# A change to a kernel

A Trainium2 kernel in Tile. Each change is traced through the code before it is run; then its result is given, and at the end why.

## The inputs

From the reference program:

~~~python
D_MODEL = 2048
BATCH = 1
SEQ = 256
DEPTH = 1
GRID_W = 64
CTX_LEN = 256
GLA_HEADS = 4
GLA_DK = 128
GLA_DV = 256
GLA_KEY_WIDTH = GLA_HEADS * GLA_DK
GLA_VAL_WIDTH = GLA_HEADS * GLA_DV
GATE_RANK = 16
GATE_TAU = 16.0
CHUNK = 64
FOURIER_GROUPS = 4
FOURIER_GROUP_DIM = 256
FOURIER_WIDTH = FOURIER_GROUPS * FOURIER_GROUP_DIM
N_BRANCHES = 2
D_FF = 4 * D_MODEL
N_MOD = 6
EPS = 1e-6
POS_TEMP = 10000.0
IN_SPLIT_WIDTHS = (GLA_KEY_WIDTH, GLA_KEY_WIDTH, GLA_VAL_WIDTH, GLA_VAL_WIDTH,
                   GATE_RANK, GATE_RANK, FOURIER_WIDTH, N_BRANCHES * D_MODEL)
IN_WIDTH = (2 * GLA_KEY_WIDTH + 2 * GLA_VAL_WIDTH + 2 * GATE_RANK
            + FOURIER_WIDTH + N_BRANCHES * D_MODEL)
HEAD_DIM = 128
D_MIX = D_MODEL
W_A = 6 * HEAD_DIM
W_B = 6 * HEAD_DIM
N_POOL_GROUPS = 4
POOL_WINDOWS = (2, 4, 8, 16)
G_C = HEAD_DIM
W_C = N_POOL_GROUPS * G_C
D_IN_TOT = 3 * W_A + 2 * W_B + W_C
K_SHORT = 3
K_CONFORMER = 31
K_FFN = 3
D_FF_2 = 5632
RMS_EPS = 1e-6
def setup_inputs(seed=0):
    out = dict(first_inputs(seed))
    for name, value in second_inputs(seed + 1).items():
        if name != "x":
            out[name + "_2"] = value
    return out
def setup_inputs(seed=0):
    import zlib
    import numpy as np
    out = dict(_drawn_inputs(seed))
    spreads = {}
    factors = {'ctx': 3.048,
     'c_ctx': 4.659,
     'norm1_g': 2.803,
     'b_lr_f': 7.175,
     'b_lr_b': 8.0,
     'gla_norm_g': 7.379,
     'conv_b_bias_2': 5.937,
     'ln_b_bias_2': 8.0,
     'conv_ffn_bias_2': 6.973,
     'norm2_g': 4.602}
    for name, (base, spread) in spreads.items():
        noise = np.random.default_rng([zlib.crc32(name.encode()), seed]).standard_normal(out[name].shape)
        drawn = base * np.exp(spread * noise) if base else spread * noise
        out[name] = __import__('jax').numpy.asarray(drawn.astype(out[name].dtype))
    for name, factor in factors.items():
        out[name] = (out[name] * factor).astype(out[name].dtype)
    return out
~~~

## The kernel

This version passes the check below. Parts that the changes do not touch are left out, as marked.

~~~python
from collections import deque
from contextlib import ExitStack
import numpy as np
import concourse.bass as bass
import concourse.tile as tile
from concourse import mybir
F32 = mybir.dt.float32
F32R = mybir.dt.float32r
I32 = mybir.dt.int32
AF = mybir.ActivationFunctionType
ALU = mybir.AluOpType
PSUM = bass.MemoryType.PSUM
P = 128
D = 2048
T = 256
KT = D // P
H = 4
DK = 128
DV = 256
RANK = 16
CH = 64
FG = 4
D_FF = 8192
D_FF2 = 5632
W_A = 768
N_MLP = D_FF // P
# ... lines 27 to 32 stand in the diff
    ("norm1_g", 16), ("norm2_g", 16), ("final_norm_g", 16), ("norm_mix_pre_2", 16),
    ("norm_mix_post_2", 16), ("norm_ffn_pre_2", 16), ("norm_ffn_post_2", 16),
    ("b_mod", 96), ("b_lr_f", 4), ("b_lr_b", 4), ("gla_norm_g", 2),
    ("conv_a_w_2", 18), ("conv_b_w_2", 186), ("conv_b_bias_2", 6), ("ln_b_gain_2", 6),
    ("ln_b_bias_2", 6), ("pool_scale_2", 4), ("conv_ffn_w_2", 264), ("conv_ffn_bias_2", 88),
]:
    VEC[_name] = (_off, _cnt)
    _off += _cnt
NV = _off
class Builder:
    def __init__(self, tc, I, out, dbg=None):
        self.tc, self.nc, self.I, self.out = tc, tc.nc, I, out
        self.todo = deque()
        self.nxt = 32
        self.V, self.A, self.PE = tc.nc.vector, tc.nc.scalar, tc.nc.tensor
    def vec(self, name, i=0, n=1):
        o, c = VEC[name]
        return self.vecs[:, o + i : o + i + n]
    def tt(self, out, a, b, op):
        self.V.tensor_tensor(out=out, in0=a, in1=b, op=op)
    def stt(self, out, a, s, b, op0, op1):
        self.V.scalar_tensor_tensor(out=out, in0=a, scalar=s, in1=b, op0=op0, op1=op1)
    def act(self, out, in_, func, **kw):
# ... lines 56 to 63 stand in the diff
        hi = self.wp.tile([P, 1024], F32R, tag="hi", bufs=4, name="hi")
        lo = self.wp.tile([P, 1024], F32R, tag="lo", bufs=4, name="lo")
        self.act(hi[:, :n], raw[:, :n], AF.Copy)
        self.tt(lo[:, :n], raw[:, :n], hi[:, :n], ALU.subtract)
        return hi, lo
    def block(self, ps, hi, lo, c0, m, pk, start, stop):
        self.mm(ps[:m, :512], hi[:, c0 : c0 + m], pk, start, False)
        self.mm(ps[:m, :256], lo[:, c0 : c0 + m], pk[:, :256], False, stop)
    def linear(self, ps, src, kts, pack, start=True, stop=True, m=P):
        n = len(kts)
        per = 1024 // m
        pieces = -(-n // per)
        done = 0
        for pc in range(pieces):
            cnt = -(-(n - done) // (pieces - pc))
            hi, lo = self.split(src[:, done * m : (done + cnt) * m], cnt * m)
            for b in range(cnt):
                i = done + b
                self.block(ps, hi, lo, b * m, m, pack(kts[i]), start and i == 0, stop and i == n - 1)
            done += cnt
    def linear_k(self, dst, src, nt, kpp, pack):
        npc = src.shape[0]
        for pc in range(npc):
            hi, lo = self.split(src[pc], kpp * nt * P)
            for kk in range(kpp):
                kt = pc * kpp + kk
                for n in range(nt):
                    for banks, pk in zip(dst, pack):
                        self.block(banks[n], hi, lo, (kk * nt + n) * P, P, pk(kt),
                                   kt == 0, kt == npc * kpp - 1)
    def evac(self, out, ps, scale=None, m=P, w=256):
        t = self.tmp.tile([P, w], F32, tag="t", bufs=3, name="ev")
        if scale is None:
            self.act(t[:m], ps[:m, 256:512], AF.Copy)
            self.tt(out, ps[:m, :256], t[:m], ALU.add)
        else:
            if isinstance(scale, float):
                self.act(t[:m], ps[:m, 256:512], AF.Copy, scale=scale)
            else:
                self.act(t[:m], ps[:m, 256:512], AF.Identity, scale=scale)
            self.stt(out, ps[:m, :256], scale, t[:m], ALU.mult, ALU.add)
    def pack(self, pk, src):
        self.act(pk[:, :256], src, AF.Copy)
        self.tt(pk[:, 256:512], src, pk[:, :256], ALU.subtract)
    def pack_scaled(self, pk, src, s):
        self.act(pk[:, :256], src, AF.Identity, scale=s)
        self.stt(pk[:, 256:512], src, s, pk[:, :256].bitcast(F32), ALU.mult, ALU.subtract)
    def colsum(self, ps, col, sqs):
        n = len(sqs)
        for j in range(2):
            for i, s in enumerate(sqs):
                self.mm(ps[:, col + j : col + j + 1], s[:, j * P : (j + 1) * P], self.ones[:, 0:1],
                        i == 0, i == n - 1)
    def rs(self, ps, n, eps, w=2):
        s = self.tmp.tile([P, 8], F32, tag="rs", bufs=4, name="rs")
        self.act(s[:, :w], ps, AF.Sqrt, scale=1.0 / n, bias=self.eps[eps])
        r = self.tmp.tile([P, 8], F32, tag="rr", bufs=4, name="rr")
        self.V.reciprocal(out=r[:, :w], in_=s[:, :w])
        return r
    def bcast(self, out_ps, r, c0=0, n=2):
        for j in range(n):
            dg = self.tmp.tile([P, P], F32, tag="dg", bufs=2, name="dg")
            self.V.tensor_scalar(out=dg, in0=self.ident, scalar1=r[:, c0 + j : c0 + j + 1], scalar2=None,
                                 op0=ALU.mult)
            self.mm(out_ps[:, j * P : (j + 1) * P], self.ones, dg, True, True)
    def bcast_sb(self, r, name, c0=0):
        ps = self.bank("bc", "ms")
        self.bcast(ps, r, c0)
        rb = self.rbp.tile([P, T], F32, tag=name, bufs=1, name=name)
        self.act(rb, ps[:, :T], AF.Copy)
        return rb
    def mod_tile(self, ti):
        acc = self.macc
        for hf in range(2):
            raw = self.wp.tile([P, 1024], F32, tag="raw", bufs=5, name="wm")
            self.nc.sync.dma_start(raw, self.I["w_modt"][ti - 32, :, hf * 1024 : (hf + 1) * 1024])
            self.stt_acc(raw, raw, self.cb[:, hf * 1024 : (hf + 1) * 1024], acc[:, hf, ti - 32 : ti - 31])
    def stt_acc(self, out, a, b, acc):
        self.V.scalar_tensor_tensor(out=out, in0=a, scalar=1.0, in1=b, op0=ALU.mult, op1=ALU.mult,
                                    accum_out=acc)
    def mod_next(self, n, limit):
        for _ in range(n):
            if self.nxt < limit:
                self.mod_tile(self.nxt)
                self.nxt += 1
    def mod_finish(self, which):
        a = (which - 2) * 16
        dst = self.mod[:, which * 16 : which * 16 + 16]
        self.tt(dst, self.macc[:, 0, a : a + 16], self.macc[:, 1, a : a + 16], ALU.add)
        self.tt(dst, dst, self.vec("b_mod", which * 16, 16), ALU.add)
    def build(self):
        with ExitStack() as es:
            tc, nc = self.tc, self.nc
            self.wp = es.enter_context(tc.tile_pool(name="wp", bufs=1))
            self.cp = es.enter_context(tc.tile_pool(name="cp", bufs=1))
# ... lines 159 to 168 stand in the diff
                with pool("sp") as self.gp:
                    self.start(cbp)
                with pool("gl") as self.gp:
                    self.latent()
                with pool("fp") as self.gp:
                    self.fourier()
                with pool("mp") as self.gp:
                    self.merge()
                    self.out_proj()
                with pool("lp") as self.gp:
                    self.mlp()
            with pool("xp") as self.gp:
# ... lines 181 to 194 left out
    def tick(self, n=1):
        for _ in range(n):
            if self.todo:
                self.todo.popleft()()
    def consts(self):
        nc, I, cp = self.nc, self.I, self.cp
        self.vecs = cp.tile([P, NV], F32, name="vecs")
        self.ident = cp.tile([P, P], F32, name="ident")
        self.ones = cp.tile([P, P], F32, name="ones")
        self.cc = cp.tile([P, KT, 2], F32, name="cc")
# ... lines 205 to 210 left out
        nc.scalar.dma_start(self.ident, I["ident"])
        self.V.memset(self.ones, 1.0)
# ... lines 213 to 215 left out
        self.V.memset(e[:, 0:1], 1e-6)
        self.V.memset(e[:, 1:2], 1e-5)
# ... lines 218 to 221 left out
    def load_c(self, pool, src, name):
        t = pool.tile([P, D], F32, name=name)
        self.nc.scalar.dma_start(t, self.I[src].to_broadcast([P, D]))
        self.act(t, t, AF.Silu)
        return t
    def add_pos(self, x, kt, n):
        if kt < 8:
            xr = x.rearrange("p k (r c) -> p k r c", c=64)
            pr = self.posr[:, kt : kt + n, :]
            for k in range(n):
                self.tt(xr[:, k], xr[:, k], pr[:, k, :].unsqueeze(2).to_broadcast([P, 4, 64]), ALU.add)
        else:
            xr = x.rearrange("p k (r c) -> p k r c", c=64)
            for r in range(4):
                self.tt(xr[:, :, r, :], xr[:, :, r, :], self.posc[:, kt - 8 : kt - 8 + n, :], ALU.add)
# ... lines 237 to 243 left out
    def start(self, cbp):
        nc, I, V, gp = self.nc, self.I, self.V, self.gp
        self.act(self.cc, self.cc, AF.Silu)
        cpk = gp.tile([P, KT, 4], F32R, name="cpk")
        self.act(cpk[:, :, 0:2], self.cc, AF.Copy)
        self.tt(cpk[:, :, 2:4], self.cc, cpk[:, :, 0:2], ALU.subtract)
# ... lines 250 to 253 left out
        self.cb = self.load_c(cbp, "c", "cb")
        ccb = self.load_c(gp, "c_ctx", "ccb")
        ps = self.bank("st", "ms")
        for kt in range(KT):
# ... lines 258 to 260 left out
            sq = gp.tile([P, 512], F32, tag="sq5", bufs=2, name="sq")
            self.act(sq, xs[i][:, k, :], AF.Square)
            for j in range(4):
                self.mm(ps[:, j : j + 1], sq[:, j * P : (j + 1) * P], self.ones[:, 0:1],
                        kt == 0 and j == 0, kt == KT - 1 and j == 3)
        r1 = self.rs(ps[:, :4], D, 1e-6, 4)
        pb = self.bank("bc", "ms")
        self.bcast(pb, r1, n=4)
        rb = gp.tile([P, 512], F32, name="rb1")
        self.act(rb, pb, AF.Copy)
        qk = [self.unit([P, 2048], name=f"qkk{i}") for i in range(2)]
        self.qkk = lambda h: qk[h // 2][:, (h % 2) * 768 : (h % 2) * 768 + 768]
        self.lr, self.wlr = qk[0][:64, 1536:2048], qk[1][:64, 1536:2048]
        vt = [self.unit([P, 4, 512], name=f"v{i}") for i in range(2)]
        self.v = lambda tt, c0, c1: vt[c0 // 512][:, tt, c0 % 512 : (c1 - 1) % 512 + 1]
        hs, HL = {}, []
# ... lines 277 to 290 stand in the diff
                    raw = self.wp.tile([P, 1024], F32, tag="raw", bufs=5, name="wmn")
                    nc.sync.dma_start(raw, src)
                for kk in range(per):
                    kt = pc * per + kk
                    c0 = kk * w
                    if split:
                        self.mm(pr[:4, :w], cpk[:, kt, :], hi[:, c0 : c0 + w], kt == 0, False)
# ... lines 298 to 314 stand in the diff
            self.tt(s1[:, ks, :], sacc[:, 0, ks, :], sacc[:, 1, ks, :], ALU.add)
            for j in range(2):
                self.tt(s1[:, ks, j], s1[:, ks, j], self.vec("b_mod", k0, nk), ALU.add)
                self.tt(a1[:, ks, j], pt[:, : 2 * nk].rearrange("p (q j) -> p q j", j=2)[:, :, j],
                        self.vec("b_mod", 16 + k0, nk), ALU.add)
                self.stt(a1[:, ks, j], a1[:, ks, j], 1.0, self.vec("norm1_g", k0, nk), ALU.add, ALU.mult)
            for kt in range(k0, k0 + nk):
                if kt % 2 == 0:
                    ht = self.unit([P, 2, 1024], F32R, f"hs{kt}")
                    hs[kt], hs[kt + 1] = ht[:, 0, :], ht[:, 1, :]
                for j in range(2):
# ... lines 326 to 332 stand in the diff
                HL.append(t)
                for k in range(4):
                    self.act(t[:, k, :].rearrange("p (a t) -> p a t", a=2),
                             hs[i * 4 + k].rearrange("p (a t) -> p a t", a=2)[:, :, 256:512], AF.Copy)
        self.HL = lambda kt: HL[kt // 4][:, kt % 4, :]
        nc.scalar.dma_start(self.wlr[0:16], I["w_lr_f"])
        nc.scalar.dma_start(self.wlr[32:48], I["w_lr_b"])
    def mod_pack(self, hi, lo, src, a, s, rb):
        t = self.tmp.tile([P, T], F32, tag="mp", bufs=2, name="mp")
        self.stt(t, src, a, rb, ALU.mult, ALU.mult)
        self.act(hi, t, AF.Identity, bias=s)
        self.stt(lo, t, s, hi.bitcast(F32), ALU.add, ALU.subtract)
    def accumulate(self, out, ps, first):
        if first:
            self.act(out, ps, AF.Copy)
        else:
            self.tt(out, out, ps, ALU.add)
    def shared(self, gi, k0, nk, hs):
        I = self.I
        npp = 1024 // (nk * P)
        def three(ps, hi, lo, c0, m, i):
            pk = hs[k0 + i]
            wh, wl = hi[:, c0 : c0 + m], lo[:, c0 : c0 + m]
            self.mm(ps[:m], wh, pk[:, :512], i == 0, False)
            self.mm(ps[:m], wh, pk[:, 512:], False, False)
            self.mm(ps[:m], wl, pk[:, :512], False, i == nk - 1)
        for pc in range(4 // npp):
            hi, lo = self.split(I[f"w_k{gi}"][pc], 1024)
            for nn in range(npp):
                ps = self.bank("k")
# ... lines 363 to 373 stand in the diff
                hi, lo = self.split(I[f"w_v{gi}"][nh, pc], 1024)
                for kk in range(2):
                    i = pc * 2 + kk
                    pk = hs[k0 + i]
                    wh, wl = hi[:, kk * 512 : (kk + 1) * 512], lo[:, kk * 512 : (kk + 1) * 512]
                    for tt in range(4):
                        o = (tt % 2) * P + (256 if tt < 2 else 0)
                        xh, xl = pk[:, o : o + P], pk[:, 512 + o : 512 + o + P]
# ... lines 382 to 387 stand in the diff
        I = self.I
        for n in range(4):
            ps = self.bank("q")
            self.linear(ps, I["w_q"][n], range(KT), self.HL)
            self.evac(self.qkk(n)[:, :256], ps, scale=float(DK) ** -0.5)
            self.mod_next(1, 80)
# ... lines 394 to 400 stand in the diff
            if n < 8:
                self.evac(self.g[:, n, :], ps)
            else:
# ... lines 404 to 538 stand in the diff
    def fourier(self):
        nc, I, gp = self.nc, self.I, self.gp
        tab = gp.tile([P, 2, 2, 256], F32, name="tab")
        nc.scalar.dma_start(tab, I["dft"])
        tp = gp.tile([P, 2, 2, 2, 256], F32R, name="tp")
        self.act(tp[:, :, :, 0, :], tab, AF.Copy)
        for hf in range(2):
            self.tt(tp[:, hf, :, 1, :], tab[:, hf], tp[:, hf, :, 0, :], ALU.subtract)
        self.yf = self.packs("yf", 2)
        for g in range(FG):
            Ah = [gp.tile([P, 512], F32R, tag=f"Ah{j}", bufs=1, name="Ah") for j in range(2)]
            Al = [gp.tile([P, 512], F32R, tag=f"Al{j}", bufs=1, name="Al") for j in range(2)]
            for j in range(2):
                ps = self.bank("f1")
                for i in range(2):
                    pk = self.uf(g * 2 + i)
                    uh, ul = pk[:, j * P : (j + 1) * P], pk[:, 256 + j * P : 256 + (j + 1) * P]
                    self.mm(ps, uh, tp[:, i, :, 0, :], i == 0, False)
                    self.mm(ps, uh, tp[:, i, :, 1, :], False, False)
                    self.mm(ps, ul, tp[:, i, :, 0, :], False, i == 1)
                self.act(Ah[j][:, :256], ps[:, :256], AF.Copy)
                self.act(Ah[j][:, 256:], ps[:, 256:], AF.Copy, scale=-1.0)
                self.tt(Al[j][:, :256], ps[:, :256], Ah[j][:, :256], ALU.subtract)
                self.stt(Al[j][:, 256:], ps[:, 256:], -1.0, Ah[j][:, 256:].bitcast(F32), ALU.mult, ALU.subtract)
            for i in range(2):
# ... lines 564 to 570 left out
                y = self.tmp.tile([P, T], F32, tag="ev2", bufs=2, name="y")
                self.evac(y, ps)
                self.pack(self.yf(g * 2 + i), y)
    def block_hl(self, ps, h, l, pk, start, stop):
        self.mm(ps, h, pk, start, False)
        self.mm(ps[:, :256], l, pk[:, :256], False, stop)
    def merge(self):
        I, gp, tmp = self.I, self.gp, self.tmp
        zp = self.packs("z")
        self.z = zp
        for n in range(KT):
            zs = []
            for b in range(2):
                ps = self.bank("gate")
                self.linear(ps, I["w_gate"][b * 16 + n], range(KT), self.HL)
# ... lines 586 to 592 left out
                self.tt(y, y, gt, ALU.mult)
                zs.append(y)
            z = gp.tile([P, T], F32, tag="zz", bufs=2, name="zz")
            self.tt(z, zs[0], zs[1], ALU.add)
# ... lines 597 to 599 left out
    def out_proj(self):
        I, gp, tmp = self.I, self.gp, self.tmp
        self.load_x()
        acc = gp.tile([P, T], F32, name="acc1")
        for n in range(KT):
            ps = self.bank("wo")
            self.linear(ps, I["w_out"][n], range(KT), self.z)
            u = tmp.tile([P, T], F32, tag="ev2", bufs=2, name="u")
            self.evac(u, ps, scale=self.mod[:, 32 + n : 33 + n])
            xs = self.x(n)
            self.tt(xs, xs, u, ALU.add)
            if n == 0:
                self.act(acc, xs, AF.Square)
            else:
                sq = tmp.tile([P, T], F32, tag="sq", bufs=2, name="sq")
                self.act(sq, xs, AF.Square)
                self.tt(acc, acc, sq, ALU.add)
# ... lines 617 to 620 left out
        self.stt(m[:, 64:80], m[:, 64:80], 1.0, self.vec("norm2_g", 0, 16), ALU.add, ALU.mult)
        ps = self.bank("st", "ms")
        self.colsum(ps, 0, [acc])
        rb = self.bcast_sb(self.rs(ps[:, :2], D, 1e-6), "rbl")
        self.h2 = self.packs("h2")
        for kt in range(KT):
            pk = self.h2(kt)
            self.mod_pack(pk[:, :256], pk[:, 256:512], self.x(kt), m[:, 64 + kt : 65 + kt], m[:, 48 + kt : 49 + kt], rb)
    def mlp(self):
        I, gp, tmp = self.I, self.gp, self.tmp
        accs = [gp.tile([P, T], F32, name=f"acc3{i}") for i in range(2)]
        g3, g4 = self.vec("final_norm_g", 0, 16), self.vec("norm_mix_pre_2", 0, 16)
        self.tt(self.g34, g3, g4, ALU.mult)
        hid = self.packs("hid", 8, gp, 2)
        for hf in range(2):
            def relu2(n, ps):
                s = tmp.tile([P, T], F32, tag="ev2", bufs=2, name="s")
                self.evac(s, ps)
                m = tmp.tile([P, T], F32, tag="sq", bufs=2, name="m")
                self.stt(m, s, 0.0, s, ALU.max, ALU.mult)
                self.pack(hid(n), m)
            n0 = 0
            if hf == 0:
                banks = [self.bank("mi") for _ in range(4)]
# ... lines 645 to 648 left out
            for n in range(n0, 32):
                ps = self.bank("mi")
                self.linear(ps, I["w_mi"][hf * 32 + n - 4], range(KT), self.h2)
# ... lines 652 to 654 left out
            if hf == 0:
# ... lines 656 to 659 left out
            for n in range(KT):
                ps = self.bank("mo")
                self.linear(ps, I["w_mo"][n, :, hf * 4096 : (hf + 1) * 4096], range(32), hid)
                u = tmp.tile([P, T], F32, tag="ev2", bufs=2, name="u")
                self.evac(u, ps, scale=self.mod[:, 80 + n : 81 + n])
                xs = self.x(n)
                self.tt(xs, xs, u, ALU.add)
                if hf == 1:
                    self.pack_scaled(self.M(n), xs, self.g34[:, n : n + 1])
                    for i in range(2):
                        kw = dict(scale=self.vec("final_norm_g", n)) if i else {}
                        if n == 0:
                            self.act(accs[i], xs, AF.Square, **kw)
                        else:
                            sq = tmp.tile([P, T], F32, tag="sq", bufs=2, name="sq")
                            self.act(sq, xs, AF.Square, **kw)
                            self.tt(accs[i], accs[i], sq, ALU.add)
        st = self.bank("st", "ms")
        self.colsum(st, 0, [accs[0]])
        self.colsum(st, 2, [accs[1]])
        r3 = self.rs(st[:, :2], D, 1e-6)
        s4 = tmp.tile([P, 2], F32, tag="s4", bufs=1, name="s4")
        self.tt(s4, r3[:, :2], r3[:, :2], ALU.mult)
        self.tt(s4, s4, st[:, 2:4], ALU.mult)
        r4 = self.rs(s4, D, 1e-6)
        r34 = tmp.tile([P, 2], F32, tag="r34", bufs=1, name="r34")
        self.tt(r34, r3[:, :2], r4[:, :2], ALU.mult)
        self.rb34 = self.bcast_sb(r34, "rbl")
        self.rb3 = self.bcast_sb(r3, "rbc")
    def mix_in(self):
        nc, I, V, gp, tmp = self.nc, self.I, self.V, self.gp, self.tmp
        self.Y = self.packs("Y")
        idx = [0]
        def lin(name):
            ps = self.bank(name)
            self.linear(ps, I["w_in2"][idx[0]], range(KT), self.M)
# ... lines 696 to 698 left out
            self.tt(o, o, self.rb34, ALU.mult)
            return o
        def conv31(i, glu, yb):
            self.act(yb, glu, AF.Identity, scale=self.vec("conv_b_w_2", 30 * 6 + i), bias=self.vec("conv_b_bias_2", i))
            for k in range(29, -1, -1):
                s = 30 - k
                self.stt(yb[:, s:], glu[:, : T - s], self.vec("conv_b_w_2", k * 6 + i), yb[:, s:], ALU.mult, ALU.add)
        yb, glus = (self.unit([P, 6, T], name=nm) for nm in ("yb", "glus"))
        for i in range(6):
# ... lines 708 to 710 left out
            self.tt(glus[:, i, :], val, gate, ALU.mult)
# ... lines 712 to 715 left out
        nc.scalar.dma_start(ic, I["invc"].to_broadcast([P, 4 * T]).rearrange("p (g t) -> p g t", g=4))
        for g in range(4):
            u = lin("uc")
            s = u
            for st in range(g + 1):
                w = 1 << st
                s2 = gp.tile([P, T], F32, tag="ws", bufs=2, name="ws")
                self.act(s2[:, :w], s[:, :w], AF.Copy)
                self.tt(s2[:, w:], s[:, w:], s[:, : T - w], ALU.add)
                s = s2
            pd = gp.tile([P, T], F32, tag="pd", bufs=2, name="pd")
            self.tt(pd, s, ic[:, g, :], ALU.mult)
            self.tt(pd, pd, u, ALU.subtract)
            ps = self.bank("pm", "ms")
            self.mm(ps[:, :T], pw[:, g, :], pd, True, True)
            y = gp.tile([P, T], F32, tag="pd", bufs=2, name="py")
            self.act(y, ps[:, :T], AF.Identity, scale=self.vec("pool_scale_2", g))
            self.pack(self.Y(12 + g), y)
        def conv_a(i):
            c = lin("ac")
            v = lin("av")
            self.tt(c, c, v, ALU.mult)
            y = gp.tile([P, T], F32, tag="ya", bufs=2, name="ya")
            self.act(y, c, AF.Identity, scale=self.vec("conv_a_w_2", 2 * 6 + i))
            for s in (1, 2):
                self.stt(y[:, s:], c[:, : T - s], self.vec("conv_a_w_2", (2 - s) * 6 + i), y[:, s:], ALU.mult, ALU.add)
            b = lin("ab")
            self.tt(y, y, b, ALU.mult)
# ... lines 744 to 746 left out
        st = self.bank("st", "ms")
        self.colsum(st, 0, [yb[:, i, :] for i in range(6)])
        mu = tmp.tile([P, 2], F32, tag="s4", bufs=1, name="mu")
        self.act(mu, st[:, :2], AF.Copy, scale=1.0 / 768)
        ps = self.bank("bc", "ms")
        self.bcast(ps, mu)
        for i in range(6):
            self.tt(yb[:, i, :], yb[:, i, :], ps[:, :T], ALU.subtract)
        for i in range(6):
            self.act(glus[:, i, :], yb[:, i, :], AF.Square)
        st = self.bank("st", "ms")
        self.colsum(st, 0, [glus[:, i, :] for i in range(6)])
        rb = self.bcast_sb(self.rs(st[:, :2], 768, 1e-5), "rb5")
        for i in range(6):
            self.tt(yb[:, i, :], yb[:, i, :], rb, ALU.mult)
            self.act(yb[:, i, :], yb[:, i, :], AF.Silu, scale=self.vec("ln_b_gain_2", i), bias=self.vec("ln_b_bias_2", i))
# ... lines 763 to 765 left out
    def mix_out(self):
        I, gp, tmp = self.I, self.gp, self.tmp
        for kt in range(KT):
            self.stt(self.x(kt), self.x(kt), self.vec("final_norm_g", kt), self.rb3, ALU.mult, ALU.mult)
        yv = self.cols16("yv")
        acc = gp.tile([P, T], F32, name="acc5")
        order = list(range(12, 16)) + list(range(6, 12)) + list(range(6))
        for n in range(KT):
            ps = self.bank("w2")
            self.linear(ps, I["w_out2"][n], order, self.Y)
            self.evac(yv(n), ps)
            if n == 0:
                self.act(acc, yv(n), AF.Square)
            else:
                sq = tmp.tile([P, T], F32, tag="sq", bufs=2, name="sq")
                self.act(sq, yv(n), AF.Square)
                self.tt(acc, acc, sq, ALU.add)
        ps = self.bank("st", "ms")
        self.colsum(ps, 0, [acc])
# ... lines 785 to 787 left out
        for kt in range(KT):
            xs = self.x(kt)
            t = tmp.tile([P, T], F32, tag="mp", bufs=2, name="t")
            self.stt(t, yv(kt), self.vec("norm_mix_post_2", kt), rb5, ALU.mult, ALU.mult)
            self.tt(xs, xs, t, ALU.add)
            self.pack_scaled(self.M2(kt), xs, self.vec("norm_ffn_pre_2", kt))
        for kt in range(KT):
            xs = self.x(kt)
            if kt == 0:
                self.act(acc6, xs, AF.Square)
            else:
                sq = tmp.tile([P, T], F32, tag="sq", bufs=2, name="sq")
                self.act(sq, xs, AF.Square)
                self.tt(acc6, acc6, sq, ALU.add)
        ps = self.bank("st", "ms")
        self.colsum(ps, 0, [acc6])
        self.rb6 = self.bcast_sb(self.rs(ps[:, :2], D, 1e-6), "rbl")
    def ffn(self):
        nc, I, gp, tmp = self.nc, self.I, self.gp, self.tmp
# ... lines 807 to 821 left out
        for hf in range(2):
# ... lines 823 to 842 left out
            for n in range(KT):
# ... lines 844 to 847 left out
                else:
# ... lines 849 to 853 left out
                    else:
                        sq = tmp.tile([P, T], F32, tag="sq", bufs=2, name="sq")
                        self.act(sq, F(n), AF.Square)
                        self.tt(acc, acc, sq, ALU.add)
        ps = self.bank("st", "ms")
# ... lines 859 to 876 left out
def host_arrays(inp):
    g = {k: np.asarray(v) for k, v in inp.items()}
    A = {}
# ... lines 880 to 884 left out
    A["sel"] = np.tile(np.eye(2, dtype=np.float32), (2, 1))
    wm = g["w_mod"][0]
    A["w_sht"] = np.ascontiguousarray(wm[:, :D].T).reshape(KT, P, D)
    for gi, (k0, nk) in enumerate(GROUPS):
# ... lines 889 to 894 left out
    lr = np.zeros((D, 64), np.float32)
    lr[:, 0:16] = w[:, 3072:3088]
    lr[:, 32:48] = w[:, 3088:3104]
    for gi, (k0, nk) in enumerate(GROUPS):
# ... lines 899 to 914 left out
    order = [b0 + i + 6 * s for i in range(6) for s in range(2)] + [c0 + i for i in range(4)]
# ... lines 916 to 918 left out
    order = list(range(12, 16)) + list(range(6, 12)) + list(range(6))
# ... lines 920 to 935 left out
    cs = np.stack([np.cos(th), np.sin(th)], axis=1) / 16.0
    A["dft"] = np.ascontiguousarray(cs.reshape(2, P, 2, 256).transpose(1, 0, 2, 3)).astype(np.float32)
    s, t = np.arange(P)[:, None], np.arange(P)[None, :]
    same = (s // CH) == (t // CH)
# ... lines 940 to 943 left out
def kernel(**inputs):
# ... lines 945 to 948 left out
    I = {}
    feed = {}
    for name, a in arrays.items():
        I[name] = nc.dram_tensor(f"in_{name}", a.shape, mybir.dt.from_np(a.dtype), kind="ExternalInput").ap()
# ... lines 953 to 959 left out
~~~

## The check

Each version is built for the chip and then run in the instruction-level simulator with its race detector on. The run must end, and the outputs must be finite and agree with the reference within bounds. A version can fail by a data race, a semaphore race, a deadlock, NaN or inf, wrong values, a read of memory that it has not written, or a refusal by the build. The simulator fills memory that was never written with NaN and refuses most reads of bytes that still belong to an earlier tile. Tile gives a tile its slot at its first write; tiles of one tag take their slots in the order in which the code first writes them, while other ready work may be reordered; a deadlock over slots is found when the kernel is built.

## Change 1, to the kernel above

~~~diff
--- before.py
+++ after.py
@@ -27,6 +27,7 @@
 N_FF = D_FF2 // P
 POOL_WINDOWS = (2, 4, 8, 16)
 GROUPS = ((0, 2), (2, 2), (4, 4), (8, 4), (12, 4))
+SPLIT_GROUPS = (2, 4)
 VEC = {}
 _off = 0
 for _name, _cnt in [
@@ -56,8 +57,8 @@
         self.A.activation(out, in_, func, **kw)
     def mm(self, ps, lhsT, rhs, start, stop):
         self.PE.matmul(ps, lhsT=lhsT, rhs=rhs, start=start, stop=stop)
-    def bank(self, name, tag="mm", dt=F32):
-        return self.psum[tag].tile([P, 512], dt, tag=tag, name=name)
+    def bank(self, name, tag=None):
+        return self.psum.tile([P, 512], F32, tag="ps", name=name)
     def split(self, src, n):
         raw = self.wp.tile([P, 1024], F32, tag="raw", bufs=5, name="raw")
         self.nc.sync.dma_start(raw[:, :n], src)
@@ -159,10 +160,7 @@
             self.up = es.enter_context(tc.tile_pool(name="up", bufs=12))
             self.tmp = es.enter_context(tc.tile_pool(name="tmp", bufs=2))
             self.rbp = es.enter_context(tc.tile_pool(name="rbp", bufs=1))
-            self.psum = {
-                "mm": es.enter_context(tc.tile_pool(name="mm", bufs=5, space=PSUM)),
-                "ms": es.enter_context(tc.tile_pool(name="ms", bufs=3, space=PSUM)),
-            }
+            self.psum = es.enter_context(tc.tile_pool(name="ps", bufs=8, space=PSUM))
             self.consts()
             pool = lambda n: tc.tile_pool(name=n, bufs=1, reuse_waits="tile")
             with pool("cbp") as cbp:
@@ -277,14 +275,14 @@
         a1 = gp.tile([P, KT, 2], F32, name="a1")
         s1 = gp.tile([P, KT, 2], F32, name="s1")
         sacc = gp.tile([P, 2, KT, 2], F32, name="sacc")
-        for gi, (k0, nk) in enumerate(GROUPS):
+        def modulation(gi):
+            k0, nk = GROUPS[gi]
             w = nk * P
-            pr = self.bank("mv", "ms")
+            pr = self.bank("mv")
             per = 1024 // w
-            for pc in range(KT // per):
-                raw = None
+            split = gi in SPLIT_GROUPS
+            def scale(pc):
                 src = I[f"w_sc{gi}"][pc]
-                split = gi in (2, 4)
                 if split:
                     hi, lo = self.split(src, 1024)
                 else:
@@ -298,17 +296,22 @@
                         self.mm(pr[:2, :w], cpk[:, kt, 0:2], lo[:, c0 : c0 + w], False, kt == KT - 1)
                     else:
                         self.mm(pr[:2, :w], self.cc[:, kt, :], raw[:, c0 : c0 + w], kt == 0, kt == KT - 1)
-            for kt in range(k0, k0 + nk):
-                for hf in range(2):
-                    raw = self.wp.tile([P, 1024], F32, tag="raw", bufs=5, name="wms")
-                    nc.sync.dma_start(raw, I["w_sht"][kt, :, hf * 1024 : (hf + 1) * 1024])
-                    for j, cb in enumerate((ccb, self.cb)):
-                        dump = raw if j else gp.tile([P, 1024], F32, tag="dump", bufs=1, name="dump")
-                        self.stt_acc(dump, raw, cb[:, hf * 1024 : (hf + 1) * 1024], sacc[:, hf, kt, j : j + 1])
+            def shift(i):
+                kt, hf = k0 + i // 2, i % 2
+                raw = self.wp.tile([P, 1024], F32, tag="raw", bufs=5, name="wms")
+                nc.sync.dma_start(raw, I["w_sht"][kt, :, hf * 1024 : (hf + 1) * 1024])
+                for j, cb in enumerate((ccb, self.cb)):
+                    dump = raw if j else gp.tile([P, 1024], F32, tag="dump", bufs=1, name="dump")
+                    self.stt_acc(dump, raw, cb[:, hf * 1024 : (hf + 1) * 1024], sacc[:, hf, kt, j : j + 1])
+            for i in range(2 * nk):
+                scale(i)
+                yield
+                shift(i)
+                yield
             m = 4 if split else 2
             row = gp.tile([4, 512], F32, tag="row", bufs=1, name="row")
             self.act(row[:m, :w], pr[:m, :w], AF.Copy)
-            pt = self.bank("mt", "ms")
+            pt = self.bank("mt")
             for q in range(nk):
                 self.mm(pt[:, q * 2 : q * 2 + 2], row[:m, q * P : (q + 1) * P], self.sel[:m, :], True, True)
             ks = slice(k0, k0 + nk)
@@ -326,7 +329,19 @@
                     self.mod_pack(hs[kt][:, j * 256 : j * 256 + 256], hs[kt][:, 512 + j * 256 : 768 + j * 256],
                                   xs[kt // 4][:, kt % 4, j * 256 : j * 256 + 256],
                                   a1[:, kt, j : j + 1], s1[:, kt, j : j + 1], rb[:, j * 256 : j * 256 + 256])
-            self.shared(gi, k0, nk, hs)
+        for _ in modulation(0):
+            pass
+        for gi, (k0, nk) in enumerate(GROUPS):
+            ahead = modulation(gi + 1) if gi + 1 < len(GROUPS) else iter(())
+            n_ahead = 4 * GROUPS[gi + 1][1] if gi + 1 < len(GROUPS) else 0
+            n_here = 4 // (8 // nk) + 1 + nk
+            done = 0
+            for i, _ in enumerate(self.shared(gi, k0, nk, hs)):
+                while done * n_here < (i + 1) * n_ahead:
+                    next(ahead, None)
+                    done += 1
+            for _ in ahead:
+                pass
             if (k0 + nk) % 4 == 0:
                 i = (k0 + nk) // 4 - 1
                 t = self.unit([P, 4, 512], F32R, f"HL{i}")
@@ -363,11 +378,13 @@
                 for i in range(nk):
                     three(ps, hi, lo, (nn * nk + i) * P, P, i)
                 self.accumulate(self.qkk(pc * npp + nn)[:, 256:768], ps, gi == 0)
+            yield
         hi, lo = self.split(I[f"w_lr{gi}"], nk * 64)
         ps = self.bank("lr")
         for i in range(nk):
             three(ps, hi, lo, i * 64, 64, i)
         self.accumulate(self.lr, ps[:64], gi == 0)
+        yield
         for nh in range(2):
             bs = [self.bank("vb") for _ in range(4)]
             for pc in range(nk // 2):
@@ -382,6 +399,7 @@
                         self.mm(bs[tt], xh, wh, i == 0, False)
                         self.mm(bs[tt], xh, wl, False, False)
                         self.mm(bs[tt], xl, wh, False, i == nk - 1)
+                yield
             for tt in range(4):
                 self.accumulate(self.v(tt, nh * 512, nh * 512 + 512), bs[tt], gi == 0)
     def latent(self):
@@ -394,7 +412,7 @@
         gt, ot = self.unit([P, 8, T], name="g"), self.unit([P, 8, T], name="o")
         self.g, self.o = gt, ot
         self.uf = self.packs("uf", 2)
-        gen = self.gla()
+        stages = self.gla()
         for n in range(16):
             ps = self.bank("gu")
             self.linear(ps, I["w_gu"][n], range(KT), self.HL)
@@ -404,135 +422,135 @@
                 u = self.tmp.tile([P, T], F32, tag="ev2", bufs=2, name="u")
                 self.evac(u, ps)
                 self.pack(self.uf(n - 8), u)
-            next(gen, None)
+            next(stages, None)
             if n % 2:
                 self.mod_next(1, 80)
-        for _ in gen:
+        for _ in stages:
             pass
     def gla(self):
         nc, I, V, gp = self.nc, self.I, self.V, self.gp
         wlr, v = self.wlr, self.v
-        nc.scalar.dma_start(wlr[0:16], I["w_lr_f"])
-        nc.scalar.dma_start(wlr[32:48], I["w_lr_b"])
+        TAU = 1.0 / 16.0
+        self.A.preload_act_table_set("natural_log_exp_and_others")
         mk = gp.tile([P, 2, P], I32, name="mk")
         nc.scalar.dma_start(mk, I["mask"])
-        rm = gp.tile([P, 2, T], F32, name="rm")
+        rm = gp.tile([P, T], F32, name="rm")
         V.memset(rm, 1.0)
-        V.memset(rm[:, 0, 0:256:64], 0.0)
-        V.memset(rm[:, 1, 63:256:64], 0.0)
-        one = gp.tile([P, T], F32, name="one")
-        V.memset(one, 1.0)
+        V.memset(rm[:, 0:256:64], 0.0)
+        one = self.ones[:, 0:1].to_broadcast([P, 255])
         msk = [gp.tile([P, T], F32, name=f"ms{d}") for d in range(2)]
         for d in range(2):
             V.memset(msk[d], 0.0)
-        ps_n = None
         sums = gp.tile([P, 8], F32, name="sums")
-        TAU = 1.0 / 16.0
-        for h in range(H):
-            po = self.bank("o", "mm")
-            for d in range(2):
-                z = self.bank("z", "ms")
-                self.mm(z, wlr[d * 32 : d * 32 + 16, h * P : (h + 1) * P], self.lr[d * 32 : d * 32 + 16, :],
-                        True, True)
-                zb = gp.tile([P, 512], F32, tag="zb", name="zb")
-                V.tensor_scalar(out=zb, in0=z, scalar1=self.vec("b_lr_b" if d else "b_lr_f", h), scalar2=None,
-                                op0=ALU.add)
-                e = gp.tile([P, 512], F32, tag="ze", name="ze")
-                self.act(e, zb, AF.Abs)
-                self.act(e, e, AF.Exp, scale=-1.0)
-                self.act(e, e, AF.Ln, bias=self.ones[:, 0:1])
-                la = zb
-                self.stt(la, zb, 0.0, e, ALU.min, ALU.subtract)
-                cs = gp.tile([P, 512], F32, tag="cs", bufs=1, name="cs")
-                if d == 0:
-                    V.tensor_tensor_scan(out=cs[:, :256], data0=rm[:, 0], data1=la[:, 256:512], initial=0.0,
-                                         op0=ALU.mult, op1=ALU.add)
-                    V.tensor_tensor_scan(out=cs[:, 256:511][:, ::-1], data0=one[:, :255], data1=la[:, 1:256][:, ::-1],
-                                         initial=0.0, op0=ALU.mult, op1=ALU.add)
-                    V.memset(cs[:, 511:512], 0.0)
-                    li = 63
-                else:
-                    V.tensor_tensor_scan(out=cs[:, :256][:, ::-1], data0=rm[:, 1][:, ::-1], data1=la[:, 256:512][:, ::-1],
-                                         initial=0.0, op0=ALU.mult, op1=ALU.add)
-                    V.tensor_tensor_scan(out=cs[:, 257:512], data0=one[:, :255], data1=la[:, 0:255],
-                                         initial=0.0, op0=ALU.mult, op1=ALU.add)
-                    V.memset(cs[:, 256:257], 0.0)
-                    li = 0
-                c4 = cs[:, :256].rearrange("p (n c) -> p n c", c=CH)
-                last = c4[:, :, li : li + 1]
-                dd = gp.tile([P, T], F32, tag="dd", bufs=2, name="dd")
-                self.tt(dd.rearrange("p (n c) -> p n c", c=CH), last.to_broadcast([P, 4, CH]), c4, ALU.subtract)
-                ex = gp.tile([P, 1028], F32, tag="ex", bufs=1, name="ex")
-                self.act(ex[:, 0:512], cs, AF.Exp, scale=TAU)
-                self.act(ex[:, 512:768], cs[:, :256], AF.Exp, scale=-TAU)
-                self.act(ex[:, 768:1024], dd, AF.Exp, scale=TAU)
-                self.act(ex[:, 1024:1028].unsqueeze(2), last, AF.Exp, scale=TAU)
-                dec = ex[:, 1024:1028]
-                qk = gp.tile([P, 512], F32, tag="qk", bufs=1, name="qk")
-                self.tt(qk, self.qkk(h)[:, :512], ex[:, 0:512], ALU.mult)
-                kk = gp.tile([P, 512], F32, tag="kk", bufs=2, name="kk")
-                self.tt(kk.rearrange("p (a t) -> p a t", a=2), self.qkk(h)[:, 512:768].unsqueeze(1).to_broadcast([P, 2, T]),
-                        ex[:, 512:1024].rearrange("p (a t) -> p a t", a=2), ALU.mult)
-                qd = qk[:, :256]
-                tr = self.bank("tr", "ms")
-                for j in range(2):
-                    self.PE.transpose(tr[:, j * P : (j + 1) * P], kk[:, 256 + j * P : 256 + (j + 1) * P], self.ident)
-                for j in range(2):
-                    self.PE.transpose(tr[:, 256 + j * P : 256 + (j + 1) * P], qk[:, 256 + j * P : 256 + (j + 1) * P],
-                                      self.ident)
-                kT = gp.tile([P, 512], F32, tag="kT", bufs=1, name="kT")
-                self.act(kT, tr, AF.Copy)
-                yield
-                s0 = self.bank("s0", "ms")
-                for j in range(2):
-                    self.mm(s0[:, :256], kT[:, 256 + j * P : 256 + (j + 1) * P], v(2 + j, h * DV, (h + 1) * DV),
-                            j == 0, j == 1)
-                S = gp.tile([P, DV], F32, tag="S", bufs=2, name="S")
-                self.act(S, s0[:, :256], AF.Copy)
-                sc = self.bank("sc", "ms")
-                for j in range(2):
-                    self.mm(sc[:, j * P : (j + 1) * P], kk[:, j * P : (j + 1) * P], qk[:, j * P : (j + 1) * P], True, True)
-                for j in range(2):
-                    V.copy_predicated(msk[d][:, j * P : (j + 1) * P], mk[:, d, :], sc[:, j * P : (j + 1) * P])
-                for j in range(2):
-                    for vh in range(2):
-                        self.mm(po[:, vh * 256 + j * P : vh * 256 + (j + 1) * P],
-                                v(j, h * DV + vh * P, h * DV + (vh + 1) * P),
-                                msk[d][:, j * P : (j + 1) * P], d == 0 and j == 0 and vh == 0, False)
-                order = range(4) if d == 0 else range(3, -1, -1)
-                for i, n in enumerate(order):
-                    for vh in range(2):
-                        self.mm(po[:, vh * 256 + n * CH : vh * 256 + (n + 1) * CH], S[:, vh * P : (vh + 1) * P],
-                                qk[:, n * CH : (n + 1) * CH], False, d == 1 and i == 3 and vh == 1)
-                    if i < 3:
-                        U = self.bank("U", "ms")
-                        r0 = (n % 2) * CH
-                        self.mm(U[:, :256], kT[r0 : r0 + CH, (n // 2) * P : (n // 2 + 1) * P],
-                                v(n // 2, h * DV, (h + 1) * DV)[r0 : r0 + CH], True, True)
-                        S2 = gp.tile([P, DV], F32, tag="S", bufs=2, name="S")
-                        self.stt(S2, S, dec[:, n : n + 1], U[:, :256], ALU.mult, ALU.add)
-                        S = S2
-                if d == 0:
-                    yield
-            oh = self.o[:, 2 * h : 2 * h + 2, :].rearrange("p a t -> p (a t)")
-            self.act(oh, po, AF.Copy)
-            sqs = [self.tmp.tile([P, T], F32, tag="sq", bufs=2, name="osq") for _ in range(2)]
-            for vh in range(2):
-                self.act(sqs[vh], po[:, vh * 256 : vh * 256 + 256], AF.Square)
-            st = self.bank("st", "ms")
-            self.colsum(st, 0, sqs)
-            V.tensor_copy(sums[:, 2 * h : 2 * h + 2], st[:, :2])
+        st = {}
+        def prep(u):
+            h, d = u // 2, u % 2
+            z = self.bank("z")
+            self.mm(z, wlr[d * 32 : d * 32 + 16, h * P : (h + 1) * P], self.lr[d * 32 : d * 32 + 16, :], True, True)
+            la = gp.tile([P, 512], F32, tag="zb", name="zb")
+            V.tensor_scalar(out=la, in0=z, scalar1=self.vec("b_lr_b" if d else "b_lr_f", h), scalar2=None,
+                            op0=ALU.add)
+            e = gp.tile([P, 512], F32, tag="ze", name="ze")
+            self.act(e, la, AF.Abs)
+            self.act(e, e, AF.Exp, scale=-1.0)
+            self.act(e, e, AF.Ln, bias=self.ones[:, 0:1])
+            self.stt(la, la, 0.0, e, ALU.min, ALU.subtract)
+            cs = gp.tile([P, 512], F32, tag="cs", bufs=1, name="cs")
+            scan = lambda out, d0, d1: V.tensor_tensor_scan(out=out, data0=d0, data1=d1, initial=0.0,
+                                                            op0=ALU.mult, op1=ALU.add)
+            if d == 0:
+                scan(cs[:, :256], rm, la[:, 256:512])
+                scan(cs[:, 256:511][:, ::-1], one, la[:, 1:256][:, ::-1])
+                V.memset(cs[:, 511:512], 0.0)
+            else:
+                scan(cs[:, :256][:, ::-1], rm, la[:, 256:512][:, ::-1])
+                scan(cs[:, 257:512], one, la[:, 0:255])
+                V.memset(cs[:, 256:257], 0.0)
+            li = 0 if d else CH - 1
+            c4 = cs[:, :256].rearrange("p (n c) -> p n c", c=CH)
+            last = c4[:, :, li : li + 1]
+            ex = gp.tile([P, 512], F32, tag="ex", bufs=1, name="ex")
+            self.tt(ex[:, 256:].rearrange("p (n c) -> p n c", c=CH), last.to_broadcast([P, 4, CH]), c4, ALU.subtract)
+            dec = gp.tile([P, 4], F32, tag="dec", bufs=4, name="dec")
+            self.act(dec.unsqueeze(2), last, AF.Exp, scale=TAU)
+            self.act(ex[:, :256], cs[:, :256], AF.Exp, scale=-TAU)
+            self.act(ex[:, 256:], ex[:, 256:], AF.Exp, scale=TAU)
+            self.act(cs, cs, AF.Exp, scale=TAU)
+            qk = gp.tile([P, 512], F32, tag="qk", bufs=3, name="qk")
+            self.tt(qk, self.qkk(h)[:, :512], cs, ALU.mult)
+            kk = gp.tile([P, 512], F32, tag="kk", bufs=2, name="kk")
+            self.tt(kk.rearrange("p (a t) -> p a t", a=2), self.qkk(h)[:, 512:768].unsqueeze(1).to_broadcast([P, 2, T]),
+                    ex.rearrange("p (a t) -> p a t", a=2), ALU.mult)
+            st[u] = dict(h=h, d=d, qk=qk, kk=kk, dec=dec)
+        def turn(u):
+            s = st[u]
+            tr = self.bank("tr")
+            for i in range(4):
+                src = s["kk"][:, 256 + i * P : 384 + i * P] if i < 2 else s["qk"][:, i * P : i * P + P]
+                self.PE.transpose(tr[:, i * P : (i + 1) * P], src, self.ident)
+            kT = s["kT"] = gp.tile([P, 512], F32, tag="kT", bufs=2, name="kT")
+            self.act(kT, tr, AF.Copy)
+        def states(u):
+            s = st[u]
+            h, d, kT, kk, qk, dec = (s[k] for k in ("h", "d", "kT", "kk", "qk", "dec"))
+            order = list(range(4)) if d == 0 else list(range(3, -1, -1))
+            pu = [self.bank("U0"), self.bank("U1")]
+            for i, n in enumerate(order[:3]):
+                r0 = (n % 2) * CH
+                self.mm(pu[i // 2][:, (i % 2) * DV : (i % 2 + 1) * DV], kT[r0 : r0 + CH, (n // 2) * P : (n // 2 + 1) * P],
+                        v(n // 2, h * DV, (h + 1) * DV)[r0 : r0 + CH], True, True)
+            for j in range(2):
+                self.mm(pu[1][:, DV:], kT[:, 256 + j * P : 256 + (j + 1) * P], v(2 + j, h * DV, (h + 1) * DV),
+                        j == 0, j == 1)
+            sc = self.bank("sc")
+            for j in range(2):
+                self.mm(sc[:, j * P : (j + 1) * P], kk[:, j * P : (j + 1) * P], qk[:, j * P : (j + 1) * P], True, True)
+            S = s["S"] = gp.tile([P, 4, DV], F32, tag="S", bufs=1, name="S")
+            self.act(S[:, 0, :], pu[1][:, DV:], AF.Copy)
+            for i in range(3):
+                self.stt(S[:, i + 1, :], S[:, i, :], dec[:, order[i] : order[i] + 1],
+                         pu[i // 2][:, (i % 2) * DV : (i % 2 + 1) * DV], ALU.mult, ALU.add)
+            for j in range(2):
+                V.copy_predicated(msk[d][:, j * P : (j + 1) * P], mk[:, d, :], sc[:, j * P : (j + 1) * P])
+        def outputs(u):
+            s = st.pop(u)
+            h, d, qk, S = (s[k] for k in ("h", "d", "qk", "S"))
+            order = list(range(4)) if d == 0 else list(range(3, -1, -1))
+            if d == 0:
+                self.po = self.bank("o")
+            po = self.po
+            for j in range(2):
+                for vh in range(2):
+                    self.mm(po[:, vh * 256 + j * P : vh * 256 + (j + 1) * P],
+                            v(j, h * DV + vh * P, h * DV + (vh + 1) * P),
+                            msk[d][:, j * P : (j + 1) * P], d == 0 and j == 0 and vh == 0, False)
+            for i, n in enumerate(order):
+                for vh in range(2):
+                    self.mm(po[:, vh * 256 + n * CH : vh * 256 + (n + 1) * CH], S[:, i, vh * P : (vh + 1) * P],
+                            qk[:, n * CH : (n + 1) * CH], False, d == 1 and i == 3 and vh == 1)
+            if d == 1:
+                self.act(self.o[:, 2 * h : 2 * h + 2, :].rearrange("p a t -> p (a t)"), po, AF.Copy)
+                sqs = [self.tmp.tile([P, T], F32, tag="sq", bufs=2, name="osq") for _ in range(2)]
+                for vh in range(2):
+                    self.act(sqs[vh], po[:, vh * 256 : vh * 256 + 256], AF.Square)
+                pn = self.bank("st")
+                self.colsum(pn, 0, sqs)
+                V.tensor_copy(sums[:, 2 * h : 2 * h + 2], pn[:, :2])
+        for r in range(2 * H + 3):
+            for k, f in ((3, outputs), (2, states), (1, turn), (0, prep)):
+                if 0 <= r - k < 2 * H:
+                    f(r - k)
             yield
         r = self.rs(sums, DV, 1e-6, 8)
         self.yg = self.packs("yg", 2)
         gf = self.g.rearrange("p a t -> p (a t)")
         self.act(gf, gf, AF.Silu)
         for h in range(H):
-            ps = self.bank("bc", "ms")
+            ps = self.bank("bc")
             self.bcast(ps, r, 2 * h)
             for vh in range(2):
                 i = 2 * h + vh
-                t = gp.tile([P, T], F32, tag="dd", bufs=2, name="on")
+                t = self.tmp.tile([P, T], F32, tag="mp", bufs=2, name="on")
                 self.stt(t, self.o[:, i, :], self.vec("gla_norm_g", vh), ps[:, :T], ALU.mult, ALU.mult)
                 self.tt(t, t, self.g[:, i, :], ALU.mult)
                 self.pack(self.yg(i), t)
~~~

### Trace

1. Hunks.
- Constants: `SPLIT_GROUPS = (2, 4)`.
- `bank`/`build`: pools "mm" (5) and "ms" (3) become one PSUM tag "ps" with 8 bufs, the `tag` argument ignored.
- `start`: group body becomes generator `modulation(gi)` with `scale`/`shift`; touches pr, pt, tags raw/hi/lo/dump/row, hs units.
- Driver loop interleaves `modulation(gi+1)` with `shared(gi)`; `shared` gains yields.
- `latent`: rename only.
- `gla`: wlr DMAs dropped, table preload added, rm one row, `one` broadcast, stages prep/turn/states/outputs, tags cs, ex, dec(4), qk(3), kk(2), kT(2), S(1), banks z, tr, U0, U1, sc, o, st.
- Tail: `t` moves to tmp tag "mp".

2. PSUM total: 8 tiles of 512 fp32, one bank each, 8 banks as before. A `dt` argument in an omitted caller is not printed.

3. `scale(i)` range. Old count KT // per; nk=2: w=256, per=4, 4 pieces = 2·nk; nk=4: per=2, 8 pieces = 2·nk. kt = pc·per+kk ends at 15. `shift(i)`: kt = k0+i//2, hf = i%2 covers every sacc entry of the group. `split` is now set before `scale` uses it.

4. Driver counts. gi=0: nk=2, npp=4, yields 1+1+2·1=4; n_here = 4//4+1+2 = 4. nk=4: npp=2, 2+1+2·2=7; n_here = 2+1+4 = 7. n_ahead = 4·nk equals the yields of modulation, so after the last yield done = n_ahead, and the tail (row, pt, a1, mod_pack) runs in `for _ in ahead`, after the final `accumulate` of shared(gi) and before shared(gi+1) reads hs. The HL copy uses k0, nk of gi: gi=1 gives i=0, hs[0..3], written already.

5. Banks in `start`: pr(gi+1) is live across shared(gi), with four "vb" banks and one of k/lr at most: under 8. The nh=1 banks need slots of nh=0 banks, whose accumulates come earlier in code. hi/lo pairs are each consumed before the yield, so 4 slots cycle. Units: hs(gi+1) is written before HL of gi, the same order of lifetimes plus at most two units earlier; the creation of the xs units is in omitted lines, so the count of 12 cannot be formed. xs of group gi+1 is freed by those same mod_packs.

6. Dropped wlr DMAs: who writes wlr? `start` ends with `dma_start(self.wlr[0:16], I["w_lr_f"])` and `[32:48]`, printed in the passing code; prep reads exactly rows d·32..d·32+16. Covered.

7. Scan mask for d=1. Old: `rm[:,1]` zero at 63,127,191,255, reversed: positions 192,128,64,0 in scan order. New `rm` unreversed is zero at 0,64,128,192. Same stream. `one` is `ones[:,0:1].to_broadcast([P,255])`, a step-0 free dim on an SBUF VectorE input; counts 255 match out and data1; all start at partition 0. The Trainium skill does not say whether a scan accepts step 0; the risk stays open and small. `preload_act_table_set` is a new call; the set name exists per the Trainium skill, "ScalarE: Activation LUTs", and the builder's method is not printed.

8. prep values. ex[:,256:] = last − c4, then exp; ex[:,:256] = exp(−τ·cs[:256]); kk = k·ex in two halves, matching old ex[512:1024]. dec reads `last` before `act(cs, cs, Exp)` overwrites in place, a WAR Tile tracks. qk = qkk[:512]·exp(cs), as before. turn: i<2 reads kk[256+i·128 : 384+i·128]; i=2,3 read qk[256:384], qk[384:512] into tr[256:], equal to the old layout.

9. Slot lifetimes, order within round r: outputs(r−3), states(r−2), turn(r−1), prep(r). qk(u): written r=u, last read outputs at u+3, which precedes prep(u+3) in code: 3 slots hold. kk(u): last read states at u+2 before prep(u+2): 2 hold. kT(u): written u+1, read u+2: 2 hold. S(u): written u+2, read by outputs at u+3 before states(u+1): 1 holds. dec: read at u+2, 4 slots. msk[d]: states(u) writes, outputs(u) reads next round, states(u+2) rewrites later. Rounds 0..10 reach outputs(7) at r=10; 11 yields, under 16 `next` calls, the twelfth running the tail at n=11 after g[0..7] are written.

10. Banks in gla: po lives two rounds; z, tr, U0, U1, sc, st, gu each release in their round. Peak 1+7 = 8 at worst, with each release depending only on earlier code; no cycle.

11. SBUF in gl: S grows 2→4 KiB, qk 2→6, kT 2→4; ex shrinks 4→2, dd (2), one (1) and half of rm (1) go: net about +2 KiB. The total cannot be formed.

12. Accumulation flags in `states`. pu[0]: two single matmuls, start and stop, columns 0:256 and 256:512; the second start clears bits, not data. pu[1]: U2 into 0:256, then j=0 start into 256:512, j=1 adds where j=0 set bits. Values correct. S[0]=s0, S[i+1]=S[i]·dec[order[i]]+U(order[i]); outputs pairs S[:,i] with chunk order[i], as the old loop did. po flags unchanged.

13. Row tiles in pu[0]. d=0: i=0, n=0, r0=0; i=1, n=1, r0=64. lhsT `kT[r0:r0+64, ...]` has K=64, M=128, so the first matmul uses array rows 0–63, the second rows 64–127, both writing `pu[0]`, all four quadrants, back to back on TensorE with no instruction between. d=1: n=3 (r0=64), then n=2 (r0=0), the same pair. The Trainium skill, "PSUM — Partial Sum Buffer", states that different row tiles may not access one bank at the same time, that software must synchronise them, and that this collision is raised at four or more columns. The Trainium skill, "TensorE: Matmul & The Clock Gate", states that matmuls in distinct row groups run concurrently, a few ns apart. Is there a wait? Tile gives two TensorE instructions queue order only; the columns 0:256 and 256:512 are disjoint, both wait on the same kT copy, and no other engine sits between. In the old code each U had its own `self.bank("U", "ms")`. Nothing closes it. First occurrence: states(0), round 2, inside `latent` at n=2.

14. pu[1]: i=2 is a 64-row tile (r0=0 for d=0, 64 for d=1) into columns 0:256, followed at once by the full 128-row s0 matmul into the same bank; it shares array rows with it, a weaker suspicion, later than step 13. The act read of pu[1] and the stt reads are different engines on one bank, which Tile serialises.

15. Tail: tag "mp" [P,T] bufs=2 matches `mod_pack`; t is consumed by `pack` each trip.

16. Weighing. Build-time risks (preload call, broadcast scan input, space, unit count) rest on unseen behaviour and are only possible. The row-tile pair into `pu[0]` of step 13 occurs on every schedule, in all eight units, with nothing ordering the two writes. The values otherwise match the old code. The expected first failure is a PSUM bank conflict reported as a data race in states(0).

Verdict before the run: it fails with a data race (chance of passing: 22 in 100).

### Result

The version failed with a data race.

~~~text
PsumBankConflict: PSUM bank conflict (core 0): PE WRITE(U0_2257) and the earlier PE WRITE(U0_2257) both use PSUM bank 6, partitions 0-31, and nothing orders them: the earlier instruction is PE instruction #1051 and engine PE is only synchronized with PE instructions through #1017. PSUM collision: two Tensor Engine matmuls from different row tiles (stationary operands at SBUF partitions 0 and 64, tiling mode 64x128) write the same PSUM bank quadrant (partitions 0-127 and 0-127) without ordering. The PE array runs different row tiles of one tiling mode concurrently; on trn2 this is NRT error 1004 (PSUM_COLLISION) at 4 or more fp32 columns per matmul and silently wrong sums at 1-2 columns.
Prior Instruction I-2259 :  PE Matmult wait:S[Activation_49]>=163 out=[dt.float32@U0_2257_set:[[512, 128], [1, 256]]] in=[dt.float32@v0_255_set:[[2048, 64], [1, 256]], dt.float32@kT_2177_set:[[512, 64], [1, 128]]] start_tensor_calc=True stop_tensor_calc=True tile_size=(64, 128) tile_position=(0, 0) 
Current Instruction I-2260 :  PE Matmult out=[dt.float32@U0_2257_set+256:[[512, 128], [1, 256]]] in=[dt.float32@v0_255_set+131072:[[2048, 64], [1, 256]], dt.float32@kT_2177_set+32768:[[512, 64], [1, 128]]] start_tensor_calc=True stop_tensor_calc=True tile_size=(64, 128) tile_position=(64, 0) 
~~~

## Trying a fix

Step 13 found this fault: U0_2257 is `pu[0]` of `states(0)`, and I-2259 and I-2260 are its i=0 and i=1 matmuls, tile positions (0, 0) and (64, 0), columns 0:256 and 256:512 of bank 6. Each row tile needs its own bank; the mixed-size neighbour in `pu[1]` is separated too.

~~~diff
--- before.py
+++ after.py
@@ -496,19 +496,19 @@
             order = list(range(4)) if d == 0 else list(range(3, -1, -1))
             pu = [self.bank("U0"), self.bank("U1")]
+            sc = self.bank("sc")
             for i, n in enumerate(order[:3]):
                 r0 = (n % 2) * CH
-                self.mm(pu[i // 2][:, (i % 2) * DV : (i % 2 + 1) * DV], kT[r0 : r0 + CH, (n // 2) * P : (n // 2 + 1) * P],
+                self.mm(pu[i % 2][:, (i // 2) * DV : (i // 2 + 1) * DV], kT[r0 : r0 + CH, (n // 2) * P : (n // 2 + 1) * P],
                         v(n // 2, h * DV, (h + 1) * DV)[r0 : r0 + CH], True, True)
             for j in range(2):
-                self.mm(pu[1][:, DV:], kT[:, 256 + j * P : 256 + (j + 1) * P], v(2 + j, h * DV, (h + 1) * DV),
+                self.mm(sc[:, DV:], kT[:, 256 + j * P : 256 + (j + 1) * P], v(2 + j, h * DV, (h + 1) * DV),
                         j == 0, j == 1)
-            sc = self.bank("sc")
             for j in range(2):
                 self.mm(sc[:, j * P : (j + 1) * P], kk[:, j * P : (j + 1) * P], qk[:, j * P : (j + 1) * P], True, True)
             S = s["S"] = gp.tile([P, 4, DV], F32, tag="S", bufs=1, name="S")
-            self.act(S[:, 0, :], pu[1][:, DV:], AF.Copy)
+            self.act(S[:, 0, :], sc[:, DV:], AF.Copy)
             for i in range(3):
                 self.stt(S[:, i + 1, :], S[:, i, :], dec[:, order[i] : order[i] + 1],
-                         pu[i // 2][:, (i % 2) * DV : (i % 2 + 1) * DV], ALU.mult, ALU.add)
+                         pu[i % 2][:, (i // 2) * DV : (i // 2 + 1) * DV], ALU.mult, ALU.add)
             for j in range(2):
                 V.copy_predicated(msk[d][:, j * P : (j + 1) * P], mk[:, d, :], sc[:, j * P : (j + 1) * P])
~~~

In both directions chunks i=0 and i=2 start at the same partition, so `pu[0]` holds one row tile and `pu[1]` holds only i=1. The initial state and the scores share `sc`, both with 128 rows; the state group ends before the scores' start flags clear bits, and the columns are disjoint. The bank count stays at three. Remaining risk lies in values or races later than `states(0)`, which the stopped run never reached. Chance of passing: 85 in 100.

The patched version passed the check.

The run confirms that the patched version passes; it was not run on a chip. The patch cures the fault: each bank of `states` now takes matmuls of one row tile, or of full height. Moving the initial state into `sc` was not tested alone, so its need is not proven. The copy to `S[:, 0, :]` and the score matmuls now share a bank, so Tile orders them against each other.

## Why change 1 failed

The Trainium skill, "PSUM — Partial Sum Buffer", decides the case: different row tiles must not write one bank at the same time, and software must order them. Disjoint columns do not help. Before the change, each such matmul took a fresh `self.bank("U", "ms")`, and two live tiles never share a bank, so the two row tiles could meet in one bank only after the earlier tile had been read and released. The fault is real on a chip: at 256 columns per matmul, that page gives error 1004.

The trace in hindsight. Step 13 decided it, with the right pair, rows, bank and unit. Step 5 rested on left-out lines for the unit count and the creation of xs; step 7 left the step-0 scan input and `preload_act_table_set` open; step 11 formed no total. The build accepted all of these, and the repair touches none of them. The pair of step 14, a 64-row matmul and then the 128-row ones in `pu[1]`, is gone from the patched version; the reported conflict stopped the failing run before that pair.

To carry over. When a change packs several matmul outputs into one PSUM tile, work out the start partition of each `lhsT` slice. Matmuls from different row tiles of one tiling mode, here partitions 0 and 64, need separate banks, a wait or an explicit drain where they write the same bank quadrant, even when their columns are disjoint.
